# A change to a kernel

A Trainium2 kernel in raw Bass. Each change is traced through the code before it is run; then its result is given, and at the end why.

## The inputs

From the reference program:

~~~python
D_MODEL = 1024
BATCH = 1
SEQ = 1024
DEPTH = 1
DEC_BATCH = 8
DEC_SEQ = 4
PAST_LEN = 1024
PAGE_SIZE = 128
N_HEADS = 8
HEAD_DIM = 64
KV_HEADS = 4
ATT_WIDTH = N_HEADS * HEAD_DIM
IDX_HEADS = 8
IDX_DIM = 64
TOPK_MAX = 256
Q_BLOCK = 128
HG_HEADS = 4
HG_KDIM = 128
HG_VDIM = 128
HG_KWIDTH = HG_HEADS * HG_KDIM
HG_VWIDTH = HG_HEADS * HG_VDIM
HG_CHUNK = 64
D_FF = 2816
ROPE_THETA = 10000.0
NORM_EPS = 1e-6
_SEGMENTS = (ATT_WIDTH, KV_HEADS * HEAD_DIM, KV_HEADS * HEAD_DIM,
             IDX_HEADS * IDX_DIM, IDX_DIM, IDX_HEADS,
             HG_KWIDTH, HG_KWIDTH, HG_VWIDTH, HG_VWIDTH,
             D_MODEL, D_MODEL)
IN_COLS = sum(_SEGMENTS)
kernel_name = 'hybrid_dsa_hgrn2_macaron_step'
F32 = jnp.float32
~~~

The reference program's inputs, by name, type and shape:

~~~text
x_prompt: float32 [1, 1024, 1024]
x_sample: float32 [8, 4, 1024]
cache_k: float32 [1, 80, 128, 4, 64]
cache_v: float32 [1, 80, 128, 4, 64]
cache_idx_k: float32 [1, 80, 128, 64]
state_hgrn: float32 [1, 8, 4, 128, 128]
page_table: int32 [8, 8]
hg_lower_bound: float32 [2, 512]
ffn1_norm: float32 [1, 1024]
ffn1_w_gate: float32 [1, 1024, 2816]
ffn1_w_up: float32 [1, 1024, 2816]
ffn1_w_down: float32 [1, 2816, 1024]
mix_norm: float32 [1, 1024]
w_in: float32 [1, 1024, 5704]
q_norm: float32 [1, 64]
k_norm: float32 [1, 64]
hg_norm: float32 [1, 128]
w_branch_attn: float32 [1, 512, 1024]
w_branch_hgrn: float32 [1, 512, 1024]
w_out: float32 [1, 1024, 1024]
ffn2_norm: float32 [1, 1024]
ffn2_w_gate: float32 [1, 1024, 2816]
ffn2_w_up: float32 [1, 1024, 2816]
ffn2_w_down: float32 [1, 2816, 1024]
~~~

## The kernel

This version passes the check below. Parts that the changes do not touch are left out, as marked.

~~~python
import math
from contextlib import ExitStack
import numpy as np
import concourse.bass as bass
from concourse import mybir
from concourse.bass import DynSlice
F32 = mybir.dt.float32
F32R = mybir.dt.float32r
I32 = mybir.dt.int32
ACT = mybir.ActivationFunctionType
ALU = mybir.AluOpType
AX = mybir.AxisListType
P = 128
# ... lines 14 to 16 left out
TILES = SEQ // P
TT = TILES + 1
DB, DT = 8, 4
NS = DB * DT
T = SEQ + NS
CH = 352
NCH = T // CH
TP = 1152
CHW = 384
# ... lines 26 to 41 left out
        for sem in self.cleared:
# ... lines 43 to 46 left out
    def sb(self, name, shape, dt=F32, side=None, align=32):
        return self.stack.enter_context(self.nc.sbuf_tensor(f"{self.tag}_{name}", shape, dt, side=side, align_bytes=align))
    def ps(self, name, shape, dt=F32):
        return self.stack.enter_context(self.nc.psum_tensor(f"{self.tag}_{name}", shape, dt))
    def sem(self, name):
        self.sems.append(self.nc.alloc_semaphore(name=f"{self.tag}_{name}"))
        return self.sems[-1]
# ... lines 54 to 56 left out
        for sem in Scope.retired:
# ... lines 58 to 64 left out
    for _ in range(count):
        nc.tensor.matmul(out, ident[:, :], ident[:, :], start=True, stop=True)
RAW = 3
# ... lines 68 to 84 left out
def feed_forward(nc, tag, xT, hhi, hlo, gain, w_gate, w_up, w_down, ident, ones, x_in=None, gain_row=None, next_gain=None,
# ... lines 86 to 90 left out
    with Scope(nc, tag) as s:
# ... lines 92 to 102 left out
        room = s.sb("room", [P, (KD + 1 if given else 12) * CHW])
# ... lines 104 to 139 left out
        if y_out is not None:
            row_stored = [s.sem(f"row_stored{n}") for n in range(2)]
            low_turned, high_turned = s.sem("low_turned"), s.sem("high_turned")
# ... lines 143 to 162 left out
        def _(sp):
            def load(i, u, wait=True):
                if wait:
                    sp.wait_ge(w_lo_done, 6 * i + u - RAW + 1)
                if u < 4:
                    src = gate_or_up(w_gate, w_up, i, u)
                    dst = raw[:, u % RAW, :].rearrange("p (k f) -> p k f", k=KD)
                else:
                    src = wd[DynSlice(2 * i + u - 4, 1)].rearrange("a p n -> (a p) n")
                    dst = raw[:, u % RAW, :]
                sp.dma_start(dst, src).then_inc(raw_loaded[u % RAW], 16)
# ... lines 174 to 252 left out
        def _(act):
# ... lines 254 to 265 left out
            def keep_x_low(n):
                act.wait_ge(x_turned, 2 * n + 1)
                nc.scalar.activation(xT[:, 0:HALF, tokens(n)], dn[:, 0, :].rearrange("p (a b) -> p a b", b=P)[:, :, 0:width(n)],
                                     ACT.Copy).then_inc(x_low_kept, 1)
            def keep_y_hi(n):
                for h in range(2):
                    act.wait_ge(y_turned, 2 * n + h + 1)
                    nc.scalar.activation(hhi[:, h * HALF:(h + 1) * HALF, tokens(n)], dn[:, 2 + h, :].rearrange(
                        "p (a b) -> p a b", b=P)[:, :, 0:width(n)], ACT.Copy).then_inc(y_hi_kept, 1)
# ... lines 275 to 291 left out
            def h_hi(e, which=(0, 1)):
# ... lines 293 to 295 left out
                for h in which:
                    act.wait_ge(scaled, 2 * (e - E0) + h + 1)
                    k = slice(h * HALF, (h + 1) * HALF)
                    nc.scalar.activation(hhi[:, k, cols(c)], full[:, k, 0:size(c)], ACT.Copy).then_inc(h_hi_done, 1)
            def hi(i, u):
# ... lines 301 to 306 left out
                nc.scalar.activation(whi[:, u, :], raw[:, u % RAW, :], ACT.Copy).then_inc(w_hi_done, 1)
# ... lines 308 to 388 left out
            if y_out is not None:
                for n in range(TT):
                    act.wait_ge(high_turned, n + 1)
# ... lines 392 to 396 left out
        def _(dve):
            steps = [0]
            def done(ins):
                ins.then_inc(step, 1)
                steps[0] += 1
                dve.wait_ge(step, steps[0])
# ... lines 403 to 572 left out
            if y_out is not None:
                n = 0
                for c in range(NCH):
                    for k in range(KD):
                        add_down(LAST, c * KD + k)
                        if c and k == 1 or c == NCH - 1 and k == KD - 1:
                            while n < tiles_within(c - 1 if k == 1 else c):
                                dve.wait_ge(low_turned, n + 1)
# ... lines 581 to 586 left out
        def _(pe):
# ... lines 588 to 607 left out
            def turn_back(n):
                pe.wait_ge(down_added, added_through(next(c for c in range(NCH) if n < tiles_within(c))))
                w = width(n)
                for h in range(2):
# ... lines 612 to 618 left out
                    m.then_inc((low_turned, high_turned)[h], 1)
# ... lines 620 to 726 left out
HD = 64
HEADS, KV = 8, 4
CW = 256
SROW = P - NS
CHUNKS = [("v", 768, 0), ("q", 0, 0), ("hv", 2632, 0), ("q", 256, 2), ("hv", 2888, CW), ("k", 512, 0), ("qi", 1024, 0),
# ... lines 732 to 745 left out
        self.room = scope.sb("hand", [P, RAW, UNIT], side="right")
# ... lines 747 to 756 left out
def token_projections(nc, hhi, hlo, w_in, q_gain, k_gain, cos, sin, ident, qT_d, kT_d, qiT_d, kiT_d, wi_d, hv_d,
# ... lines 758 to 762 left out
    with Scope(nc, "tok") as s:
# ... lines 764 to 783 left out
        turned = s.ps("turned", [P, 2, 4, P])
# ... lines 785 to 819 left out
        def _(sp):
# ... lines 821 to 830 left out
            def store_stage(m):
                c = STEPS[m][0]
                sp.wait_ge(kept_done, count(turns, m + 1))
                dst = {"q": qT_d, "k": kT_d, "qi": qiT_d, "qk": qiT_d}[kind(m)]
                b, at = CHUNKS[c][2], stage_of(c) % 2
                sp.dma_start(dst[b:b + 2].rearrange("b p t -> p b t"), stage[:, at, :, :]).then_inc(stage_stored[at], 16)
# ... lines 837 to 840 left out
            for dst, src in ((gains[:, 0, :], q_gain.partition_broadcast(P)), (gains[:, 1, :], k_gain.partition_broadcast(P)),
                             (cs[:, :, :], cos), (sn[:, :, :], sin)):
                sp.dma_start(dst, src).then_inc(tables_in, 16)
# ... lines 844 to 848 left out
            for m in range(M):
# ... lines 850 to 864 left out
                if kind(m) == "k":
                    dst = k_prompt[at] if n < TILES else k_sample
                    sp.dma_start(dst, o).then_inc(out_stored[m % 4], 16)
                elif kind(m) == "v":
                    dst = v_prompt[at] if n < TILES else v_sample
                    sp.dma_start(dst, o).then_inc(out_stored[m % 4], 16)
                elif kind(m) == "hv":
                    dst = hv_d[n * P:n * P + (P if n < TILES else NS), CHUNKS[c][2]:CHUNKS[c][2] + CW]
                    sp.dma_start(dst, o).then_inc(out_stored[m % 4], 16)
                elif kind(m) == "qk":
                    sp.wait_ge(out_done, m + 1)
                    dst = ki_prompt[at] if n < TILES else ki_sample
                    sp.dma_start(dst, ki_out[rows, n % 2, 0:HD]).then_inc(ki_stored[n % 2], 16)
                    dst = wi_d[n * P:n * P + (P if n < TILES else NS)]
                    sp.dma_start(dst, ki_out[rows, n % 2, 2 * HD:2 * HD + HEADS]).then_inc(ki_stored[n % 2], 16)
# ... lines 880 to 932 left out
        def _(act):
            def hi(c):
                to = weights(whi, c)
                act.wait_ge(w_loaded[c % 2], 16 * ((c + 1) // 2))
                if kind_of(c) == "qk":
                    act.wait_ge(w_loaded[(c + 1) % 2], 16 * (c // 2 + 1))
                    act.wait_ge(proj_done, max(STEPS.index((x, TT - 1)) for x in (c - 2, c - 3)) + 1)
                    nc.scalar.activation(to[:, :, CW:QK], raw[(c + 1) % 2][:, :, 0:KI_COLS], ACT.Copy)
                elif c >= WS:
                    act.wait_ge(proj_done, STEPS.index((c - WS, TT - 1)) + 1)
                nc.scalar.activation(to[:, :, 0:CW], raw[c % 2], ACT.Copy).then_inc(w_hi_done, 1)
# ... lines 944 to 960 left out
            for x in range(2):
                k = slice(x * KD // 2, (x + 1) * KD // 2)
                nc.scalar.activation(whi[:, 0, k, :], hand.first[:, k, :], ACT.Copy).then_inc(first_hi, 1)
            for m in range(M):
# ... lines 965 to 970 left out
                nc.scalar.activation(taken[:, m % 4, :], proj[:, m % 4, 0:CW], ACT.Copy).then_inc(take_done, 1)
# ... lines 972 to 982 left out
        def _(dve):
            steps = [0]
            def done(ins):
                ins.then_inc(step, 1)
                steps[0] += 1
                dve.wait_ge(step, steps[0])
# ... lines 989 to 1003 left out
            for m in range(M):
# ... lines 1005 to 1032 left out
                elif kind(m) == "qk":
# ... lines 1034 to 1042 left out
                    nc.vector.tensor_scalar(ki_out[:, n % 2, 2 * HD:2 * HD + HEADS], ki_in[:, slot, HD:KI_COLS],
                                            float(HEADS) ** -0.5, None, ALU.mult).then_inc(out_done, 1)
# ... lines 1045 to 1059 left out
PADB = P + DT
# ... lines 1061 to 1078 left out
def index_scores(nc, scores, qiT_d, kiT_d, wi_d, pages, pages_in, same_token, new_floor, ident, first, weights):
    with Scope(nc, "idx") as s:
        q_raw = s.sb("q_raw", [P, HEADS, P])
        q_both = s.sb("q_both", [P, 2, HEADS, P], F32R)
# ... lines 1083 to 1085 left out
        w = s.sb("w", [P, TILES, HEADS])
# ... lines 1087 to 1093 left out
        k_raw, wide = relu_room[:, 0:T], relu_room[:, T:T + DB * PADB]
# ... lines 1095 to 1098 left out
        turned = s.ps("turned", [P, 2, 512])
# ... lines 1100 to 1113 left out
        steps = [(t, h) for t in range(2, TILES) for h in range(HEADS)]
# ... lines 1115 to 1122 left out
        def _(sp):
            sp.dma_start(q_new[:, :, :], qiT_d[:, :, SEQ:T].rearrange("b p t -> p b t")).then_inc(q_new_in, 16)
            sp.dma_start(k_raw, kiT_d[0]).then_inc(kiT_in, 16)
# ... lines 1126 to 1132 left out
            for t in range(2, TILES):
                if t >= 3:
                    sp.wait_ge(q_lo_done, t - 2)
                for half in range(2):
                    for e in range(2):
                        sp.dma_start(q_raw[half * HD:(half + 1) * HD, :, :].rearrange("p (b e) t -> p e b t", e=2)[:, e],
# ... lines 1139 to 1141 left out
        def _(pool):
            s.clear_retired(pool)
            pool.wait_ge(k_hi_done, 1)
            nc.gpsimd.tensor_tensor(k_lo[:, :], k_raw, k_hi[:, :], ALU.subtract).then_inc(k_lo_done, 1)
# ... lines 1146 to 1152 left out
            for t in range(2, TILES):
                if t + 2 < TILES:
                    split_lo(pool, t + 2)
                pool.wait_ge(head_added, HEADS * (t - 1))
# ... lines 1157 to 1160 left out
        def _(pe):
            def turn(b):
# ... lines 1163 to 1166 left out
                for x in range(2):
                    for g in range(4):
                        for half in range(2):
                            last = nc.tensor.matmul(turned[half * HD:(half + 1) * HD, x, g * PS:(g + 1) * PS],
                                                    pages[:, PAGES * b + 4 * x + g, :], ident[:, :], start=True, stop=True)
                    last.then_inc(page_turned, 1)
            def by_halves(out, q, b, k_high, k_low):
                terms = ((wide_hi, k_high), (wide_hi, k_low), (wide_lo, k_high))
                for n, (query, key) in enumerate(terms):
                    for half in range(2):
                        r = slice(half * HD, (half + 1) * HD)
                        last = nc.tensor.matmul(out(half), query[r, q], key(r), start=(b == 0 and n == 0),
# ... lines 1179 to 1184 left out
            for b in range(DB):
# ... lines 1186 to 1190 left out
                for x in range(2):
                    cols = slice(x * 512, (x + 1) * 512)
                    by_halves(lambda half: big[:, (3 * half + x) * 512:(3 * half + x + 1) * 512], q, b,
                              lambda r: past_hi[r, b % 2, cols], lambda r: past_lo[r, b % 2, cols])
                cols = slice(SEQ + DT * b, SEQ + DT * (b + 1))
                last = by_halves(lambda half: big[:, (3 * half + 2) * 512:(3 * half + 2) * 512 + DT], q, b,
                                 lambda r: k_hi[r, cols], lambda r: k_lo[r, cols])
                last.then_inc(seq_scored, 1)
            idle_products(nc, turned[:, 0, 0:P], ident, 16)
# ... lines 1200 to 1206 left out
            for a, (t, h) in enumerate(steps):
# ... lines 1208 to 1221 left out
            idle_products(nc, turned[:, 0, 0:P], ident, 28)
        def split_hi(t):
            nc.scalar.wait_ge(q_in, 64 * (t - 1))
            if t >= 4:
                nc.scalar.wait_ge(head_scored, HEADS * (t - 3))
            nc.scalar.activation(q_both[:, t % 2, :, :], q_raw[:, :, :], ACT.Copy).then_inc(q_hi_done, 1)
        @block.scalar
        def _(act):
            act.wait_ge(kiT_in, 16)
            nc.scalar.activation(k_hi[:, :], k_raw, ACT.Copy).then_inc(k_hi_done, 1)
            act.wait_ge(spread_done, 1)
            nc.scalar.activation(wide_hi[:, :], wide, ACT.Copy).then_inc(wide_hi_done, 1)
            for b in range(DB):
                for x in range(2):
# ... lines 1236 to 1239 left out
                    nc.scalar.activation(past_hi[:, b % 2, cols], turned[:, x, :], ACT.Copy).then_inc(past_hi_done, 1)
                if b in (3, 4):
                    act.wait_ge(first.loaded[b - 3], 16)
                    nc.scalar.activation(first.whi[:, b - 3, :], first.raw[:, b - 3, :], ACT.Copy).then_inc(first.hi_done, 1)
# ... lines 1244 to 1246 left out
            for half in range(2):
                nc.scalar.activation(relus[:, half, 0:SW], big[:, half * 1536:half * 1536 + SW], ACT.Relu,
                                     scale=HD ** -0.5).then_inc(sample_relu, 1)
            for a, (t, h) in enumerate(steps):
# ... lines 1251 to 1264 left out
        def _(dve):
# ... lines 1266 to 1273 left out
            for b in range(DB):
                for x in range(2):
                    cols = slice(x * 512, (x + 1) * 512)
                    dve.wait_ge(past_hi_done, 2 * b + x + 1)
                    nc.vector.tensor_tensor(past_lo[:, b % 2, cols], turned[:, x, :], past_hi[:, b % 2, cols],
# ... lines 1279 to 1292 left out
            for a, (t, h) in enumerate(steps):
# ... lines 1294 to 1302 left out
SECTIONS = [("silu", 1608, 2, 0), ("silu", 3144, 2, 4), ("forget", 2120, 2, 8), ("gate", 3656, 8, 16)]
FEATS = 32
def select_keys_and_project(nc, scores, masks, hhi, hlo, w_in, feat_d, table, pages, pages_in, cache_k, first):
    with Scope(nc, "sel") as s:
# ... lines 1307 to 1325 left out
        pairs_before = [sum(x[2] for x in SECTIONS[:n]) for n in range(len(SECTIONS) + 1)]
        stored_per = {"silu": 1, "forget": 2, "gate": 1}
        stored_before = [sum(x[2] * stored_per[x[0]] for x in SECTIONS[:n]) for n in range(len(SECTIONS) + 1)]
        def sections(engine, body, peel_last=False):
            for n, (_, _, pairs, _) in enumerate(SECTIONS):
# ... lines 1331 to 1335 left out
                with engine.Fori(begin, end) as i:
                    body(n, i, i + pairs_before[n], False)
            if peel_last:
                body(len(SECTIONS) - 1, end, end + pairs_before[-2], False, True)
# ... lines 1340 to 1381 left out
        def _(act):
            def hi(u, pair):
                act.wait_ge(w_loaded[u], 16 * pair + 16)
                nc.scalar.activation(whi[:, u, :], raw[:, u, :], ACT.Copy).then_inc(w_hi_done, 1)
            def body(n, i, pair, at_first, last=False):
                kind, _, _, at = SECTIONS[n]
                for u in range(2):
                    if not at_first:
                        stored = stored_before[n] + stored_per[kind] * i
                        act.wait_ge(stage_stored[u], 16 * stored)
# ... lines 1392 to 1412 left out
        def _(dve):
            steps = [0]
# ... lines 1415 to 1423 left out
            def done(ins, at=None):
                ins.then_inc(step, 1)
                steps[0] += 1
                dve.wait_ge(step, steps[0] if at is None else at)
# ... lines 1428 to 1432 left out
            done(nc.vector.tensor_tensor(thr[:, :], flip[:, :], bit[:, 0:1].broadcast_to([P, SLABS]), ALU.bitwise_xor))
            base, per = steps[0], 3
            with dve.Fori(0, 31) as r:
                at = [per * r + (base + 1 + n) for n in range(per)]
                done(nc.vector.tensor_tensor(ahead[:, :], thr[:, :], bit[:, DynSlice(r + 1, 1)].broadcast_to([P, SLABS]),
                                             ALU.bitwise_xor), at[0])
                count_all(r + 1)
                done(nc.vector.scalar_tensor_tensor(drop[:, :], count[:, :], TOPK - 0.5,
                                                    bitf[:, DynSlice(r, 1)].broadcast_to([P, SLABS]), ALU.is_lt, ALU.mult), at[1])
                done(nc.vector.tensor_tensor(thr[:, :], ahead[:, :], drop[:, :], ALU.bitwise_xor), at[2])
            steps[0] = base + per * 31
# ... lines 1444 to 1454 left out
def attention(nc, mixed_d, masks, pages, first_pages_in, table, qT_d, kT_d, v_prompt, v_sample, cache_k, cache_v, causal, own,
              ident, values_in):
    SP_PAGES = 5
    PAGE_SHARES = 4
    LAST_SHARE = 16
    with Scope(nc, "att") as s:
        tile_out = s.sb("tile_out", [P, 2, 4, P])
# ... lines 1462 to 1464 left out
        q_raw = s.sb("q_raw", [P, HEADS, P])
        q_both = s.sb("q_both", [P, 2, HEADS, P], F32R)
# ... lines 1467 to 1473 left out
        past = s.sb("past", [P, 2, 2, PAST])
        logits = s.sb("logits", [P, 2, SW])
        probs_room = s.sb("probs", [P, 3 * SW])
# ... lines 1477 to 1491 stand in the diff
        loaded = {n: s.sem(f"{n}_in") for n in names}
        pages_in = [s.sem(f"pages_in{n}") for n in range(SLOTS)]
        zeroed, spread_done = s.sem("zeroed"), s.sem("spread_done")
# ... lines 1495 to 1497 left out
        s_share, s_new, s_out, s_kept = s.sem("s_share"), s.sem("s_new"), s.sem("s_out"), s.sem("s_kept")
        new_turned, new_kept = s.sem("new_turned"), s.sem("new_kept")
        scored, masked, top_done, bias_done, exp_done = (s.sem("scored"), s.sem("masked"), s.sem("top_done"),
# ... lines 1501 to 1514 stand in the diff
            return (a + 2) % 3
        SCALE = HD ** -0.5
        out_ps = big[:, 4 * 512:5 * 512]
# ... lines 1518 to 1524 stand in the diff
                engine.dma_start(pages[:, PAGES * (b % SLOTS) + g, :], cache[DynSlice(page, 1)].rearrange("a s d -> (a s) d")
                                 ).then_inc(sems[b % SLOTS], 16)
        out_steps = [HEADS * (i + 1) + 4 if i else LAST_SHARE + 2 for i in range(TILES)]
# ... lines 1528 to 1535 left out
        def _(pool):
            s.clear_retired(pool)
            def split_q(i):
                pool.wait_ge(q_in, 32 * i + 32)
                if i >= 2:
                    pool.wait_ge(scored, HEADS * (i - 1))
# ... lines 1542 to 1545 left out
                pool.wait_ge(lo_done, i + 3)
            for G in range(2):
                pool.wait_ge(loaded[f"k{G}"], 32)
                hi, lo = k_hi[:, 2 * G:2 * G + 2, :], k_lo[:, 2 * G:2 * G + 2, :]
# ... lines 1550 to 1560 stand in the diff
                                ("k_new", k_new[:, :, :], kT_d[:, :, SEQ:T].rearrange("b p t -> p b t"))):
                sp.dma_start(dst, src).then_inc(loaded[n], 16)
            def load_q(i):
                t = tile(i)
                if i:
                    sp.wait_ge(lo_done, i + 2)
                for half in range(2):
                    sp.dma_start(q_raw[half * HD:(half + 1) * HD, :, :],
                                 qT_d[:, :, t * P:(t + 1) * P].rearrange("b (e p) t -> p (b e) t", e=2)).then_inc(q_in, 16)
            def store(i):
                t = tile(i)
                sp.wait_ge(out_kept, i + 1)
                sp.dma_start(mixed_d[0:4, :, t * P:(t + 1) * P].rearrange("b p t -> p b t"), tile_out[:, i % 2, :, :]
                             ).then_inc(stored[i % 2], 16)
            for G in range(2):
                for half in range(2):
                    sp.dma_start(k_raw[G][half * HD:(half + 1) * HD],
                                 kT_d[G, :, 0:SEQ].rearrange("(e p) t -> p e t", e=2)).then_inc(loaded[f"k{G}"], 16)
            load_q(0)
# ... lines 1580 to 1593 stand in the diff
                    sp.dma_start(mixed_d[0:4, :, SEQ:T].rearrange("b p t -> p b t"), new_out[:, :, :]).then_inc(new_stored, 16)
            store(TILES - 2)
            store(TILES - 1)
            for n in range(2):
                sp.wait_ge(stored[n], 16 * TILES // 2)
            sp.wait_ge(new_stored, 16)
        @block.tensor
        def _(pe):
            def turn(b):
# ... lines 1603 to 1606 left out
                for f in range(4):
# ... lines 1608 to 1610 left out
                    for g in range(4):
                        last = nc.tensor.transpose(turned[:, x, g * PS:(g + 1) * PS],
# ... lines 1613 to 1634 left out
            def score(a):
                i, h = steps[a]
# ... lines 1637 to 1649 left out
            idle_products(nc, turned[:, 0, 0:P], ident, 22)
# ... lines 1651 to 1653 left out
            for f in range(4):
# ... lines 1655 to 1657 left out
                for g in range(4):
                    last = nc.tensor.transpose(turned[:, x, g * P:(g + 1) * P],
                                               probs[:, G, (4 * x + g) * PS:(4 * x + g + 1) * PS], ident[:, :])
                last.then_inc(page_turned, 1)
            pe.wait_ge(s_new, 2)
            for G in range(2):
                last = nc.tensor.transpose(out_ps[0:NS, G * P:(G + 1) * P],
# ... lines 1665 to 1676 left out
            def mix_pages(share):
                b, share = divmod(share, PAGE_SHARES)
                if share == 0:
                    pe.wait_ge(pages_in[b % SLOTS], 16 * (PAGES * (DB // SLOTS - 1) + SP_PAGES * (b // SLOTS + 1)))
                    pe.wait_ge(values_in[b % SLOTS], 16 * (PAGES - SP_PAGES) * (b // SLOTS + 1))
                lo = share * 2 * PAGES // PAGE_SHARES
# ... lines 1683 to 1689 left out
                                                pages[:, PAGES * (b % SLOTS) + n, kv * HD:(kv + 1) * HD],
                                                p[:, :, DT * b:DT * (b + 1)], start=False,
                                                stop=(b == DB - 1 and G == 1 and n == PAGES - 1))
                if share == PAGE_SHARES - 1:
# ... lines 1694 to 1744 stand in the diff
            for b in range(DB):
                for G in range(2):
                    act.wait_ge(page_turned, 4 * b + 2 * G + 2)
                    if b >= 2:
                        act.wait_ge(seq_scored, b - 1)
                    nc.scalar.activation(past[:, b % 2, G, 512:1024], turned[:, 1, :], ACT.Copy).then_inc(high_kept, 1)
                if b + SLOTS < DB:
                    load_pages(act, cache_k, b + SLOTS, pages_in, range(SP_PAGES, PAGES))
            def exps(a):
                i, h = steps[a]
                n = (tile(i) + 1) * P
# ... lines 1756 to 1763 stand in the diff
                                     scale=SCALE, accum_out=mass[:, (i + 1) % 2, h:h + 1]).then_inc(exp_done, 1)
            act.wait_ge(lo_done, 2)
            for G in range(2):
                act.wait_ge(s_bias, G + 1)
                nc.scalar.activation(probs[:, G, :], logits[:, G, :], ACT.Exp, bias=bias[:, G:G + 1], scale=SCALE,
                                     accum_out=mass[:, 0, G:G + 1]).then_inc(s_exp, 1)
            exps(0)
            for G in range(2):
                act.wait_ge(page_turned, 4 * DB + 2 * G + 2)
# ... lines 1773 to 1788 stand in the diff
                    for G in range(2):
# ... lines 1790 to 1802 stand in the diff
            dve.wait_ge(zeroed, 1)
            dve.wait_ge(loaded["q_new"], 16)
            nc.vector.tensor_copy(spread(wide[:, :]), q_new[:, :, :].rearrange("p h (b j) -> p b h j", j=DT)
                                  ).then_inc(spread_done, 1)
            for b in range(DB):
                for G in range(2):
# ... lines 1809 to 1811 left out
                    nc.vector.tensor_copy(past[:, b % 2, G, 0:512], turned[:, 0, :]).then_inc(low_kept, 1)
# ... lines 1813 to 1819 left out
            for G in range(2):
                dve.wait_ge(s_exp, G + 1)
                nc.vector.reciprocal(share[:, G:G + 1], mass[:, 0, G:G + 1]).then_inc(s_share, 1)
                dve.wait_ge(s_share, G + 1)
                nc.vector.tensor_scalar(probs[:, G, :], probs[:, G, :], share[:, G:G + 1], None, ALU.mult).then_inc(s_norm, 1)
                dve.wait_ge(s_norm, G + 1)
                nc.vector.tensor_tensor(new_probs[:, G, :, :], own_sb[:, :, :],
                                        probs[:, G, PAST:SW].unsqueeze(1).broadcast_to([P, DB, DT]), ALU.mult
                                        ).then_inc(s_new, 1)
            def masked_scores(a):
                i, h = steps[a]
# ... lines 1831 to 1835 left out
                else:
                    dve.wait_ge(exp_done, a - 1)
# ... lines 1838 to 1846 left out
            for G in range(2):
                dve.wait_ge(page_turned, 4 * DB + 2 * G + 1)
                nc.vector.tensor_copy(s_probsT[:, G, 0:4, :].rearrange("p a b -> p (a b)"), turned[:, 0, :]
                                      ).then_inc(low_kept, 1)
# ... lines 1851 to 1881 stand in the diff
LATE = NL - 2
UW = SEQ // 2 + NS
def recurrence(nc, mixed_d, feat_d, hv_d, state_in, state_prompt, state_sample, bound, hg_gain, resets, level_masks,
# ... lines 1885 to 1887 left out
    with Scope(nc, "hg") as s:
        f = s.sb("f", [P, T])
        G = s.sb("G", [P, T])
# ... lines 1891 to 1926 left out
        turned = s.ps("turned", [P, 512])
        kd_ps, st_ps = turned[:, 0:P], turned[:, P:2 * P]
# ... lines 1929 to 1969 left out
        def heads(engine, unit):
# ... lines 1971 to 1985 left out
        def tile(n):
            return slice(n * P, (n + 1) * P) if n < TILES else slice(SEQ, T)
        def half(x, n, late):
# ... lines 1989 to 2007 left out
        def _(sp):
            sp.dma_start(lb_in[:, :, :], bound).then_inc(bound_in, 16)
            def feat(b, h, u, dst, sem):
                sp.dma_start(dst[:, COLS[u]], feat_d[DynSlice(b + h, 1)][:, :, COLS[u]].rearrange("a p t -> (a p) t")
# ... lines 2012 to 2019 left out
            def load_q(h, u):
                wait(sp, pairs_done, halves_through(h - 1, CHUNKS_OF[u][-1]))
                feat(0, h, u, q, q_loaded)
# ... lines 2023 to 2047 left out
            load_q(0, 0)
# ... lines 2049 to 2053 left out
            load_q(0, 1)
            load_gate(0, 0)
            def unit(h, u, after, before, beyond):
# ... lines 2057 to 2070 left out
                if beyond:
                    load_f(*beyond)
                    load_k(*beyond)
                    load_q(*beyond)
# ... lines 2075 to 2092 left out
        def _(pool):
# ... lines 2094 to 2114 left out
            for n in range(1, LATE + 1):
                last = nc.gpsimd.memset(half(kL[:, n - 1, 0:span(n, 1).stop], n, 1), 0.0)
# ... lines 2117 to 2121 left out
            heads(pool, unit)
# ... lines 2123 to 2128 left out
        def _(act):
# ... lines 2130 to 2140 left out
            def scaled_keys(h, u):
                wait(act, pairs_done, halves_through(h - 1, CHUNKS_OF[u][-1]))
                nc.scalar.activation(kL[:, LATE, COLS[u]], k_in[:, COLS[u]], ACT.Copy, scale=omlb[:, DynSlice(h, 1)]
# ... lines 2144 to 2152 left out
            def decays(h, u, passes):
                U = 2 * h + u
                lo = COLS[u].start
                for n in passes:
# ... lines 2157 to 2173 left out
                    else:
                        k = half(kL[:, n - 1, span(n, u)], n, 0)
# ... lines 2176 to 2196 left out
            def keep_kd(h, n):
# ... lines 2198 to 2204 left out
                nc.scalar.activation(kdT[0:w, n % 2, :], kd_ps[0:w, 0:P], ACT.Copy).then_inc(kdT_ready, 1)
            def keep_o(h, n):
                w = P if n < TILES else NS
                act.wait_ge(o_done, TT * h + n + 1)
                nc.scalar.activation(oT[:, tile(n)], o_ps[:, 0:w], ACT.Copy).then_inc(o_kept, 1)
# ... lines 2210 to 2254 left out
        def _(dve):
# ... lines 2256 to 2283 left out
            def distances(h, u, passes):
                U = 2 * h + u
                lo = COLS[u].start
                for n in passes:
                    if n == 0:
# ... lines 2289 to 2292 left out
                        if u:
                            wait(dve, kd_turned, chunks_through(h - 1, u))
                            ends = G[:, SEQ:T].rearrange("p (n b) -> p n b", b=DT)[:, :, DT - 1:DT]
                            nc.vector.tensor_tensor(kd[:, SEQ:T].rearrange("p (n b) -> p n b", b=DT),
                                                    kk[:, SEQ:T].rearrange("p (n b) -> p n b", b=DT),
                                                    ends.broadcast_to([P, DB, DT]), ALU.add)
                        starts = G[:, lo:lo + SEQ // 2].rearrange("p (c t) -> p c t", t=P)[:, :, HD - 1]
                        last = nc.vector.tensor_scalar(middle[:, u, :], starts, -1.0, None, ALU.mult)
                    else:
# ... lines 2302 to 2304 left out
                        at = at.broadcast_to([P, (x.stop - x.start) // (2 * b), b])
                        wait(dve, qL_ready, (NL - 1) * U)
                        nc.vector.tensor_tensor(blocks(decay[:, n - 1, within(n, u)], n), half(G[:, x], n, 1), at, ALU.subtract)
# ... lines 2308 to 2585 left out
        for G in range(2):
# ... lines 2587 to 2589 left out
def merge(nc, xT, x_in, mixed_d, feat_d, w_attn, w_hgrn, w_out, raw, w_loaded, ident, ones, end, w_gate, w_up, end_gain):
    RING = 3
    with Scope(nc, "merge") as s:
# ... lines 2593 to 2603 left out
        SQUARES = 2 * RING
# ... lines 2605 to 2610 left out
        out_ps = s.ps("out_ps", [P, 4, 512])
# ... lines 2612 to 2699 left out
        def _(act):
            def hi(u):
                nc.scalar.activation(whi[:, u, :], raw[:, u, :], ACT.Copy).then_inc(w_hi_done, 1)
            def square(m):
                for c in range(NCH):
# ... lines 2705 to 2708 left out
                    dst = squares[:, n % SQUARES, :] if m else square_sums[:, c * CH:(c + 1) * CH]
                    nc.scalar.activation(dst, xT[:, m, c * CH:(c + 1) * CH], ACT.Square).then_inc(squared, 1)
# ... lines 2711 to 2715 left out
            def end_hi(u):
                act.wait_ge(end.loaded, 16 * u + 16)
                nc.scalar.activation(end.whi[:, u, :], end_raw, ACT.Copy).then_inc(end.w_hi_done, 1)
            for n, (c, j) in enumerate(parts):
                act.wait_ge(branch_in[n % RING], 16 * (n // RING) + 16)
                nc.scalar.activation(part_of(bhi, c, j), branch[:, n % RING, :, :], ACT.Copy).then_inc(b_hi_done, 1)
# ... lines 2722 to 2750 left out
        def _(dve):
# ... lines 2752 to 2771 left out
            def add(i, u, c):
# ... lines 2773 to 2775 left out
                nc.vector.tensor_tensor(x, x, out_ps[:, y % 3, 0:CH], ALU.add).then_inc(out_added, 1)
            def last_add(n):
                dve.wait_ge(out_done, 18 + n + 1)
                x = xT[:, KD - 2 + n % 2, n // 2 * CH:(n // 2 + 1) * CH]
                nc.vector.tensor_tensor(x, x, out_ps[:, n % 3, 0:CH], ALU.add).then_inc(out_added, 1)
# ... lines 2781 to 2898 left out
def build(nc, a, o):
# ... lines 2900 to 2907 left out
    with Scope(nc, "core") as s:
        ident = s.sb("ident", [P, P])
# ... lines 2910 to 2914 left out
        with Scope(nc, "front") as front:
# ... lines 2916 to 2924 left out
            with Scope(nc, "proj") as proj:
# ... lines 2926 to 2937 left out
                mix = Scope(nc, "mix").__enter__()
# ... lines 2939 to 2971 left out
def shape_tables():
    half = HD // 2
# ... lines 2974 to 3018 left out
~~~

## The check

Each version is built for the chip and then run in the instruction-level simulator with its race detector on. The run must end, and the outputs must be finite and agree with the reference within bounds. A version can fail by a data race, a semaphore race, a deadlock, NaN or inf, wrong values, a read of memory that it has not written, or a refusal by the build. The simulator fills memory that was never written with NaN and refuses most reads of bytes that still belong to an earlier tile.

## Change 1, to the kernel above

~~~diff
--- before.py
+++ after.py
@@ -1477,15 +1477,15 @@
         probs = probs_room[:, :].rearrange("p (n k) -> p n k", n=3)
         new_probs = s.sb("new_probs", [P, 2, DB, DT])
         s_probsT = s.sb("s_probsT", [P, 2, PAGES, P])
-        probsT = s.sb("probsT", [P, 2, TILES, P])
+        probsT = s.sb("probsT", [P, 4, TILES, P])
         new_probsT = s.sb("new_probsT", [NS, 2, P])
-        k_raw = [probsT[:, :, :, :].rearrange("p a b c -> p a (b c)"),
+        k_raw = [probsT[:, 0:2, :, :].rearrange("p a b c -> p a (b c)"),
                  probs_room[:, 0:2 * SEQ].rearrange("p (e t) -> p e t", e=2)]
         top = s.sb("top", [P, 2])
         bias = s.sb("bias", [P, 2])
         mass = s.sb("mass", [P, 2, HEADS])
         share = s.sb("share", [P, HEADS])
-        heads = s.sb("heads", [P, HEADS * HD])
+        share_wide = s.sb("share_wide", [P, HEADS * HD])
         big = s.ps("big", [P, 6 * 512])
         turned = s.ps("turned", [P, 2, 512])
         names = ("q_new", "k_new", "k0", "k1", "v", "v_new", "causal", "own")
@@ -1501,14 +1501,20 @@
                                                          s.sem("bias_done"), s.sem("exp_done"))
         low_turned, high_turned, low_ready, high_ready = (s.sem("low_turned"), s.sem("high_turned"), s.sem("low_ready"),
                                                           s.sem("high_ready"))
-        mixed, share_done, heads_done, out_turned, out_kept = (s.sem("mixed"), s.sem("share_done"), s.sem("heads_done"),
-                                                               s.sem("out_turned"), s.sem("out_kept"))
+        mixed, share_done, share_spread, heads_done, share_turned, out_kept = (
+            s.sem("mixed"), s.sem("share_done"), s.sem("share_spread"), s.sem("heads_done"), s.sem("share_turned"),
+            s.sem("out_kept"))
         stored = [s.sem(f"stored{n}") for n in range(2)]
         new_stored = s.sem("new_stored")
         q_in = s.sem("q_in")
         hi_done, lo_done = s.sem("hi_done"), s.sem("lo_done")
         block = s.block()
-        steps = [(i, h) for i in range(TILES) for h in range(HEADS)]
+        steps = [(i, 4 * G + 2 * g + r) for i in range(TILES) for G in range(2) for r in range(2) for g in range(2)]
+        PAIR = HEADS // 2
+        def pairs_before(a):
+            return a // 2
+        def low_tiles(t):
+            return (t + 2) // 2
         def tile(i):
             return TILES - 1 - i
         def room(a):
@@ -1518,7 +1524,7 @@
         back_ps = big[:, 5 * 512:6 * 512]
         s_out_ps = big[:, 5 * 512:5 * 512 + 4 * NS].rearrange("p (G c) -> p G c", G=2)
         def high_before(a):
-            return sum(1 for i, _ in steps[:a] if tile(i) >= 4)
+            return sum(1 for i, _ in steps[:a] if tile(i) >= 1)
         def load_pages(engine, cache, b, sems, which):
             for g in which:
                 page = engine.value_load(table[0:1, PAGES * b + g:PAGES * b + g + 1], min_val=0, max_val=N_POOL - 1)
@@ -1550,11 +1556,23 @@
                 nc.gpsimd.tensor_copy(hi, k_raw[G]).then_inc(hi_done, 1)
                 pool.wait_ge(hi_done, G + 1)
                 nc.gpsimd.tensor_tensor(lo, k_raw[G], hi, ALU.subtract).then_inc(lo_done, 1)
+            def spread_share(i):
+                pool.wait_ge(share_done, i + 1)
+                if i:
+                    pool.wait_ge(share_turned, i)
+                half = HEADS * HD // 2
+                for G in range(2):
+                    dst = share_wide[:, G * half:(G + 1) * half].rearrange("p (r g d) -> p r g d", r=2, g=2)
+                    src = share[:, 4 * G:4 * G + 4].rearrange("p (g r) -> p r g", g=2).unsqueeze(3)
+                    nc.gpsimd.tensor_copy(dst, src.broadcast_to([P, 2, 2, HD])).then_inc(share_spread, 1)
             split_q(0)
             split_q(1)
             load_values(pool, range(SP_PAGES, PAGES), values_in)
             for i in range(2, TILES):
                 split_q(i)
+                spread_share(i - 2)
+            spread_share(TILES - 2)
+            spread_share(TILES - 1)
         @block.sync
         def _(sp):
             for n, dst, src in (("q_new", q_new[:, :, :], qT_d[:, :, SEQ:T].rearrange("b p t -> p b t")),
@@ -1580,14 +1598,17 @@
             for b in range(SLOTS, DB):
                 sp.wait_ge(page_turned, 4 * (b - SLOTS + 1))
                 load_pages(sp, cache_k, b, pages_in, range(SP_PAGES))
+                if b == DB - 2:
+                    load_q(1)
             for n, dst, src in (("v", v[:, :, :], v_prompt.rearrange("(n p) d -> p n d", p=P)),
                                 ("v_new", v_new[:, :], v_sample), ("own", own_sb[:, :, :], own),
                                 ("causal", causal_sb[:, :], causal)):
                 sp.dma_start(dst, src).then_inc(loaded[n], 16)
-            load_q(1)
+            load_q(2)
             load_values(sp, range(SP_PAGES), pages_in)
             for i in range(2, TILES):
-                load_q(i)
+                if i + 1 < TILES:
+                    load_q(i + 1)
                 store(i - 2)
                 if i == 3:
                     sp.wait_ge(s_kept, 2)
@@ -1694,51 +1715,67 @@
                     last.then_inc(s_out, 1)
             def turn_probs(a):
                 t = tile(steps[a][0])
+                m = low_tiles(t)
                 pe.wait_ge(exp_done, a + 1)
-                for x in range(1 if t < 4 else 2):
-                    if x == 0 and a:
-                        pe.wait_ge(low_ready, a)
-                    if x == 1 and high_before(a):
+                if a:
+                    pe.wait_ge(low_ready, a)
+                for j in range(m):
+                    last = nc.tensor.transpose(turned[:, 0, j * P:(j + 1) * P], probs[:, room(a), j * P:(j + 1) * P], ident[:, :])
+                last.then_inc(low_turned, 1)
+                if t:
+                    if a:
                         pe.wait_ge(high_ready, high_before(a))
-                    for j in range(4 * x, min(4 * x + 4, t + 1)):
-                        last = nc.tensor.transpose(turned[:, x, (j - 4 * x) * P:(j - 4 * x + 1) * P],
+                    for j in range(m, t + 1):
+                        last = nc.tensor.transpose(turned[:, 1, (j - m) * P:(j - m + 1) * P],
                                                    probs[:, room(a), j * P:(j + 1) * P], ident[:, :])
-                    last.then_inc((low_turned, high_turned)[x], 1)
-            def mix(a):
+                    last.then_inc(high_turned, 1)
+            def mix_low(a):
                 i, h = steps[a]
-                t = tile(i)
-                if a == 0:
+                if a == 1:
                     pe.wait_ge(loaded["v"], 16)
-                if h == 0 and i:
-                    pe.wait_ge(heads_done, 2 * i)
+                if a % HEADS == 1 and i:
+                    pe.wait_ge(heads_done, i)
                 pe.wait_ge(low_ready, a + 1)
-                if t >= 4:
-                    pe.wait_ge(high_ready, high_before(a + 1))
-                for j in range(t + 1):
-                    last = nc.tensor.matmul(out_ps[:, h * HD:(h + 1) * HD], probsT[:, a % 2, j, :],
-                                            v[:, j, h // 2 * HD:(h // 2 + 1) * HD], start=(j == 0), stop=(j == t))
-                last.then_inc(mixed, 1)
-            def turn_out(i):
-                pe.wait_ge(heads_done, 2 * i + 2)
+                last = mix_tiles(a, range(low_tiles(tile(i))))
+                if tile(i) == 0:
+                    last.then_inc(mixed, 1)
+            def mix_high(a):
+                t = tile(steps[a][0])
+                pe.wait_ge(high_ready, high_before(a + 1))
+                mix_tiles(a, range(low_tiles(t), t + 1)).then_inc(mixed, 1)
+            def mix_tiles(a, tiles):
+                t = tile(steps[a][0])
+                n = a % HEADS // 2
+                G = n // 2
+                for j in tiles:
+                    for g in range(2):
+                        last = nc.tensor.matmul(out_ps[g * HD:(g + 1) * HD, n * P:(n + 1) * P],
+                                                v[:, j, (2 * G + g) * HD:(2 * G + g + 1) * HD], probsT[:, (a - 1 + g) % 4, j, :],
+                                                start=(j == 0), stop=(j == t))
+                return last
+            def turn_share(i):
+                pe.wait_ge(share_spread, 2 * i + 2)
                 if i:
                     pe.wait_ge(out_kept, i)
                 else:
                     pe.wait_ge(s_kept, 2)
                 for n in range(4):
-                    last = nc.tensor.transpose(back_ps[:, n * P:(n + 1) * P], heads[:, n * P:(n + 1) * P], ident[:, :])
-                last.then_inc(out_turned, 1)
-            for a in range(len(steps) + 5):
+                    last = nc.tensor.transpose(back_ps[:, n * P:(n + 1) * P], share_wide[:, n * P:(n + 1) * P], ident[:, :])
+                last.then_inc(share_turned, 1)
+            for a in range(len(steps) + 6):
                 if 2 <= a < len(steps):
                     score(a)
-                if 2 <= a <= len(steps) + 1:
-                    turn_probs(a - 2)
-                if 3 <= a <= len(steps) + 2:
-                    mix(a - 3)
+                if 5 <= a <= len(steps) + 3 and a % 2 == 1:
+                    mix_low(a - 4)
+                if 6 <= a <= len(steps) + 4 and a % 2 == 0 and tile(steps[a - 5][0]):
+                    mix_high(a - 5)
                 if 1 <= a <= LAST_SHARE:
                     for x in range(DB * PAGE_SHARES // LAST_SHARE):
                         mix_pages((a - 1) * (DB * PAGE_SHARES // LAST_SHARE) + x)
+                if 2 <= a <= len(steps) + 1:
+                    turn_probs(a - 2)
                 if a in out_steps:
-                    turn_out(out_steps.index(a))
+                    turn_share(out_steps.index(a))
         @block.scalar
         def _(act):
             act.wait_ge(spread_done, 1)
@@ -1756,8 +1793,7 @@
                 act.wait_ge(bias_done, a + 1)
                 if a >= 3:
                     act.wait_ge(low_turned, a - 2)
-                    if high_before(a - 2):
-                        act.wait_ge(high_turned, high_before(a - 2))
+                    act.wait_ge(high_turned, high_before(a - 2))
                 if h == 0 and i >= 2:
                     act.wait_ge(share_done, i - 1)
                 nc.scalar.activation(probs[:, room(a), 0:n], logits[:, a % 2, 0:n], ACT.Exp, bias=bias[:, a % 2:a % 2 + 1],
@@ -1773,16 +1809,24 @@
                 nc.scalar.activation(s_probsT[:, G, 4:8, :].rearrange("p a b -> p (a b)"), turned[:, 1, :], ACT.Copy
                                      ).then_inc(high_kept, 1)
             act.wait_ge(s_new, 2)
-            for a in range(len(steps) + 5):
+            for a in range(len(steps) + 6):
                 if 0 < a < len(steps):
                     exps(a)
-                if 2 <= a <= len(steps) + 1 and tile(steps[a - 2][0]) >= 4:
+                if a >= 12 and (a - 4) % HEADS == 0:
+                    i = (a - 4) // HEADS - 1
+                    act.wait_ge(mixed, PAIR * (i + 1))
+                    if i >= 2:
+                        act.wait_ge(stored[i % 2], 16 * (i // 2))
+                    nc.scalar.activation(tile_out[:, i % 2, :, :], out_ps.rearrange("p (a b) -> p a b", b=P), ACT.Copy
+                                         ).then_inc(heads_done, 1)
+                if 2 <= a <= len(steps) + 1 and tile(steps[a - 2][0]) >= 1:
                     t = tile(steps[a - 2][0])
+                    m = low_tiles(t)
                     act.wait_ge(high_turned, high_before(a - 1))
-                    if a >= 4:
-                        act.wait_ge(mixed, a - 3)
-                    nc.scalar.activation(probsT[:, a % 2, 4:t + 1, :],
-                                         turned[:, 1, 0:(t - 3) * P].rearrange("p (a b) -> p a b", b=P), ACT.Copy
+                    if a >= 6:
+                        act.wait_ge(mixed, pairs_before(a - 6) + 1)
+                    nc.scalar.activation(probsT[:, (a - 2) % 4, m:t + 1, :],
+                                         turned[:, 1, 0:(t + 1 - m) * P].rearrange("p (a b) -> p a b", b=P), ACT.Copy
                                          ).then_inc(high_ready, 1)
                 if a == LAST_SHARE + 1:
                     act.wait_ge(s_out, DB)
@@ -1790,13 +1834,6 @@
                         nc.scalar.activation(new_out[:, 2 * G:2 * G + 2, :],
                                              s_out_ps[:, G, :].rearrange("p (r t) -> p r t", t=NS), ACT.Copy
                                              ).then_inc(s_kept, 1)
-                if a in out_steps:
-                    i = out_steps.index(a)
-                    act.wait_ge(out_turned, i + 1)
-                    if i >= 2:
-                        act.wait_ge(stored[i % 2], 16 * (i // 2))
-                    nc.scalar.activation(tile_out[:, i % 2, :, :], back_ps.rearrange("p (a b) -> p a b", b=P), ACT.Copy
-                                         ).then_inc(out_kept, 1)
         @block.vector
         def _(dve):
             nc.vector.memset(wide[:, :], 0.0).then_inc(zeroed, 1)
@@ -1851,31 +1888,28 @@
             dve.wait_ge(new_turned, 1)
             nc.vector.tensor_copy(new_probsT[:, :, :].rearrange("p a b -> p (a b)"), out_ps[0:NS, 0:2 * P]
                                   ).then_inc(new_kept, 1)
-            for a in range(len(steps) + 5):
-                if a >= 11 and (a - 3) % HEADS == 0:
-                    i = (a - 3) // HEADS - 1
+            for a in range(len(steps) + 6):
+                if a >= 10 and (a - 2) % HEADS == 0:
+                    i = (a - 2) // HEADS - 1
+                    dve.wait_ge(exp_done, HEADS * (i + 1))
                     if i:
-                        dve.wait_ge(heads_done, 2 * i)
+                        dve.wait_ge(share_spread, 2 * i)
                     nc.vector.reciprocal(share[:, :], mass[:, (i + 1) % 2, :]).then_inc(share_done, 1)
-                    dve.wait_ge(share_done, i + 1)
-                    dve.wait_ge(mixed, HEADS * (i + 1))
-                    if i:
-                        dve.wait_ge(out_turned, i)
-                    half = HEADS * HD // 2
-                    for G in range(2):
-                        src = out_ps[:, G * half:(G + 1) * half].rearrange("p (g r d) -> p g r d", g=2, r=2)
-                        dst = heads[:, G * half:(G + 1) * half].rearrange("p (r g d) -> p g r d", g=2, r=2)
-                        w = share[:, 4 * G:4 * G + 4].rearrange("p (g r) -> p g r", g=2).unsqueeze(3)
-                        nc.vector.tensor_tensor(dst, src, w.broadcast_to([P, 2, 2, HD]), ALU.mult).then_inc(heads_done, 1)
                 if 0 < a < len(steps):
                     masked_scores(a)
                 if 2 <= a <= len(steps) + 1:
-                    n = min(tile(steps[a - 2][0]) + 1, 4)
+                    n = low_tiles(tile(steps[a - 2][0]))
                     dve.wait_ge(low_turned, a - 1)
-                    if a >= 4:
-                        dve.wait_ge(mixed, a - 3)
-                    nc.vector.tensor_copy(probsT[:, a % 2, 0:n, :],
+                    if a >= 6:
+                        dve.wait_ge(mixed, pairs_before(a - 6) + 1)
+                    nc.vector.tensor_copy(probsT[:, (a - 2) % 4, 0:n, :],
                                           turned[:, 0, 0:n * P].rearrange("p (a b) -> p a b", b=P)).then_inc(low_ready, 1)
+                if a - 1 in out_steps:
+                    i = out_steps.index(a - 1)
+                    dve.wait_ge(share_turned, i + 1)
+                    dve.wait_ge(heads_done, i + 1)
+                    whole = tile_out[:, i % 2, :, :].rearrange("p a b -> p (a b)")
+                    nc.vector.tensor_tensor(whole, whole, back_ps, ALU.mult).then_inc(out_kept, 1)
 HG = 4
 LEVELS = [64, 32, 16, 8, 4, 2, 1]
 NL = len(LEVELS) + 1
~~~

### Trace

1. Hunks in order.
- `probsT` grows from 2 to 4 slots (8 KiB more per partition); `k_raw[0]` views slots 0 and 1; `heads` becomes `share_wide`, same size.
- Semaphores: `share_spread` and `share_turned` come, `out_turned` goes, `heads_done` and `out_kept` change producer.
- `steps` runs heads as 0,2,1,3,4,6,5,7; `pairs_before` and `low_tiles` are new.
- `high_before` counts tiles >= 1.
- Pool gains `spread_share`.
- SP issues `load_q` one tile earlier.
- PE: `turn_probs` splits at `low_tiles`; `mix` becomes `mix_low`/`mix_high` with v stationary; `turn_share` transposes shares into bank 5; `turn_probs` moves to after the mixing.
- ACT: the copy of `out_ps` (bank 4) to `tile_out`; new slots for high copies.
- DVE: reciprocal earlier, low copies to four slots, final multiply into `tile_out`.

2. Is the layout right? Step a%8 = 4G+2r+g carries head 4G+2g+r, so n = a%8//2 = 2G+r. `out_ps[g * HD:(g + 1) * HD, n * P:(n + 1) * P]` takes kv head 2G+g, which is h//2. Old `heads` had columns (G, r, g, d), whose transpose is block 2G+r, partition 64g+d: the same place. `share_wide` uses "(r g d)" filled from share[4G+2g+r], so its transpose lines up with `out_ps` element for element. With lhsT = v [keys, 64] and rhs = `probsT` [keys, queries], the product is [64, queries]. Values agree.

3. Do the slots agree? Step s is copied at a = s+2 into `(a - 2) % 4` = s%4. Mixing odd step s reads `(a - 1 + g) % 4`: for s=1 slots 0,1; for s=7 slots 2,3; for s=63 slots 2,3. Low tiles are 4,4,3,3,2,2,1,1 for t=7..0, high counts 4,3,3,2,2,1,1,0; none exceeds the four blocks of a `turned` bank, and together they cover 0..t.

4. Is a slot overwritten too soon? At a=6 step 4 goes to slot 0 (step 0's), waiting `mixed` >= pairs_before(0)+1 = 1. At a=12 step 10 goes to slot 2, last used by step 6 of pair 3; it waits mixed >= 4. At a=13, again 4. At a=65 step 63 replaces step 59 (pair 29): pairs_before(59)+1 = 30. ACT has the same formula. `mixed` rises once a pair on its last matmul, and the Trainium skill's TensorE page says matmuls complete in program order, so both g halves have been read.

5. Can two accumulation groups in bank 4 harm each other? j=0,g=0 starts on partitions 0-63, then j=0,g=1 on 64-127, alternating. The Trainium skill's PSUM page makes the cleared region the bank times the written quadrants; 0-1 and 2-3 are disjoint. Between `mix_low(s)` and `mix_high(s)` the printed PE writes go to `turned` and bank 5; the targets inside `score` are left out. The next pair starts only after `mix_high(s)`: PE iteration s+5 against s+6. Clearing bits leaves finished data in place. For t=0, `stop=(j == t)` falls inside `mix_low`, which then increments `mixed`. Groups are sound.

6. Bank hand-overs. Bank 4: ACT at a=12 waits mixed >= 4, reads, increments `heads_done`; `mix_low(9)` at PE a=13 waits `heads_done` >= 1. Bank 5: `turn_share(0)` waits `s_kept` >= 2, later ones `out_kept` >= i, which DVE sets on the multiply that reads the bank. `turned` bank 0: PE waits `low_ready` >= a. Bank 1: `high_ready` >= high_before(a), and the ACT wait uses high_before(a-1), which includes step a-2. For a=0 there is no wait, as in the old text; the waits after the sample copies are partly in omitted lines, and the order of `mix_pages` at a=1 before `turn_probs(0)` is unchanged. `exps(a)` reuses room of step a-3 and waits low_turned a-2 and high_turned for steps through a-3.

7. Who writes the shares and when? DVE at a=10 waits `exp_done` >= 8 and, for i>=1, `share_spread` >= 2i before overwriting `share`. Pool waits `share_done` >= i+1 and, before overwriting `share_wide`, `share_turned` >= i. PE waits `share_spread` >= 2i+2, both copies. The `mass` half returns to ACT at h==0, i>=2 by `share_done` >= i-1; the first step of each tile is still h==0. The removed same-engine wait on `share_done` guarded a DVE reader that no longer exists.

8. `tile_out`: ACT writes it after `stored[i % 2]` >= 16*(i//2); DVE waits `share_turned` and `heads_done` >= i+1; SP stores after `out_kept` >= i+1. For i=7, ACT at a=68 needs 48 on stored1, that is stores 1, 3, 5; store 5 is issued on out_kept 6, DVE a=53. The last multiply is at DVE a=69, inside range(70).

9. Does anything circle? PE a=12: `score(12)`, then `mix_high(7)` needs high_ready 8 from ACT a=9; ACT and DVE at a=12 then wait mixed 4. Because `turn_probs(10)` follows, it waits only on low_ready 10, DVE a=11, whose mixed need is 3, PE a=10. Start: `mix_low(1)` at PE a=5 needs low_ready 2, DVE a=3. End: `mix_low(63)` at PE a=67 gives mixed 32 for ACT a=68.
Share chain: DVE a=10 lets Pool spread(0); PE a=18 turns it; DVE a=18 needs share_spread 2, then gives share_done 2; Pool spread(1) needs share_turned 1 from PE a=18; PE a=20 needs share_spread 4 and out_kept 1 from DVE a=19. All point backwards.

10. Could Pool's new waits starve queries? Pool runs split_q(2), spread(0), split_q(3), spread(1), split_q(4). Split_q(4) needs scored 24 and comes after spread(1), which needs PE a=18; score(32) is far later. SP: load_q(3) waits lo_done 5 (two for k, three splits) before store(0), so split_q(3) does not depend on store(0). Load_q(1) at b=6 waits lo_done 3 from split_q(0), which needs q_in 32; load_q(2) waits 4, from split_q(1). These finish before Pool enters `load_values`. `q_in` never has two tiles in flight, since each load waits for the previous tile's split.

11. Legality. The multiply has one PSUM input and one SBUF input. Pool copies SBUF to SBUF with a broadcast step of 0, fp32. Output partitions 64-127 with M=64 are a legal column tile, since the Trainium skill ties column tile to start partition at multiples of 32. `probsT` growth is 8 KiB; the sum cannot be formed from printed lines, nor can the semaphore total.

12. `score` and `masked_scores` bodies are partly left out; a hidden dependence on head order cannot be excluded, but printed uses take h from `steps`, and h==0 and h==7 keep their ends of each tile.

13. Weighing: no printed line gives a fault. The riskiest access is the overwriting of a `probsT` slot at a=6, closed by `mixed, pairs_before(a - 6) + 1`; next is the in-place `tile_out` multiply, closed by the `heads_done` wait. Remaining doubt is SBUF room and unseen lines. The forecast is a pass.

Verdict before the run: it passes the check (chance of passing: 84 in 100).

### Result

The version passed the check.

## Why change 1 passed

A near version deadlocked:

~~~text
DeadlockException: Deadlock detected!
simulate(): machine quiescent with 5 timeline(s) still parked — deadlock:
  The program has branches, so an instruction said to be still to come may never run.
  Core 0: SP is stuck at I-11850 (DMACopy, kernel.py:1591): att_out_kept (Sem110) is 7 and must be >= 8. Everything found on this core that adds to it has run; DVE I-14872 (TensorTensor, kernel.py:1912) is the last in program order.
[cut]
~~~

From that version to this one:

~~~diff
--- before.py
+++ after.py
@@ -1763,5 +1763,5 @@
                     last = nc.tensor.transpose(back_ps[:, n * P:(n + 1) * P], share_wide[:, n * P:(n + 1) * P], ident[:, :])
                 last.then_inc(share_turned, 1)
-            for a in range(len(steps) + 5):
+            for a in range(len(steps) + 6):
                 if 2 <= a < len(steps):
                     score(a)
@@ -1810,5 +1810,5 @@
                                      ).then_inc(high_kept, 1)
             act.wait_ge(s_new, 2)
-            for a in range(len(steps) + 5):
+            for a in range(len(steps) + 6):
                 if 0 < a < len(steps):
                     exps(a)
@@ -1889,5 +1889,5 @@
             nc.vector.tensor_copy(new_probsT[:, :, :].rearrange("p a b -> p (a b)"), out_ps[0:NS, 0:2 * P]
                                   ).then_inc(new_kept, 1)
-            for a in range(len(steps) + 5):
+            for a in range(len(steps) + 6):
                 if a >= 10 and (a - 2) % HEADS == 0:
                     i = (a - 2) // HEADS - 1
~~~

The tail of the pipeline could most easily have broken. `out_steps` ends at 8*8+4 = 68, and DVE runs the final multiply one trip later, under `if a - 1 in out_steps`, so i = 7 needs a = 69. `range(len(steps) + 6)` has 70 trips, 0 to 69, and reaches it. The near version's `range(len(steps) + 5)` stops at 68: the multiply carrying `.then_inc(out_kept, 1)` is issued only for i = 0 to 6. SP's `store(TILES - 1)` waits `out_kept` for 8. The message says exactly this: `att_out_kept` "is 7 and must be >= 8", and everything found that adds to it has run, a DVE TensorTensor being the last.

Only the DVE bound matters. PE's `turn_share(7)` at 68 and ACT's copy at a = 68, where (68 - 4) % 8 is 0, both fit in 69 trips, and neither queue has printed work at 69. The rule, that a wait needs increments that add up to the value it names, comes from the code and the message.

Inside the loop, slot reuse holds by `mixed, pairs_before(a - 6) + 1`, and the in-place multiply by its waits on `share_turned` and `heads_done`. The simulator pass settles nothing about a chip.

The trace in hindsight. Step 8 decided it: "The last multiply is at DVE a=69, inside range(70)" is the count the near version misses.

Step 9 is false where it says `turn_probs(10)` "waits only on low_ready 10". It also waits `exp_done` >= 11 and, since tile 6 is nonzero, `high_ready` >= 10. These come from ACT at a = 10 and a = 11, so the conclusion of no cycle stands.

Step 11 left SBUF room and the semaphore total open, and step 12 left the bodies of `score` and `masked_scores` open; step 6 leaned partly on omitted sample-copy waits. The pass settles these for this build and simulation.

To carry over. When a software-pipelined loop gains a stage placed one trip later on an engine, compute the last trip index of that stage on that engine and compare it with the loop bound and with the final count another queue waits for.
